# A change to a kernel

A Trainium2 kernel in Tile for eight cores. Each change is traced through the code before it is run; then its result is given, and at the end why.

## The inputs

From the reference program:

~~~python
D_MODEL = 1024
BATCH = 1
SEQ = 1024
DEPTH = 1
CHUNK = 64
HEAD_DIM = 64
RWKV_WIDTH = D_MODEL // 2
RWKV_HEADS = RWKV_WIDTH // HEAD_DIM
SC_WIDTH = D_MODEL // 4
SC_KERNEL = 3
CF_WIDTH = D_MODEL // 4
CF_KERNEL = 31
MIX_WIDTH = RWKV_WIDTH + SC_WIDTH + CF_WIDTH
IN_WIDTH = 3 * RWKV_WIDTH + 3 * SC_WIDTH + 2 * CF_WIDTH
DECAY_RANK = 64
ICLR_RANK = 64
GATE_RANK = 128
FFN_HIDDEN = ((8 * D_MODEL + 3 * 256 - 1) // (3 * 256)) * 256
NORM_EPS = 1e-6
LN_EPS = 1e-5
GN_EPS = 64e-5
kernel_name = "hymba_rwkv7_shortconv_conformer_trunk"
_drawn_inputs = setup_float32
def setup_float32(seed: int = 0) -> dict:
    key = jax.random.key(0)
    ks = iter(jax.random.split(key, 40))
    nrm = lambda shape, s: jax.random.normal(next(ks), shape, jnp.float32) * s
    unif = lambda shape: jax.random.uniform(next(ks), shape, jnp.float32)
    L = DEPTH
    return {
        "x": nrm((BATCH, SEQ, D_MODEL), 1.0),
        "w_in": nrm((L, D_MODEL, IN_WIDTH), D_MODEL ** -0.5),
        "mu_rkv": unif((L, 3 * RWKV_WIDTH)),
        "mu_wag": unif((L, 3, D_MODEL)),
        "w0": nrm((L, RWKV_WIDTH), 0.5),
        "w1": nrm((L, D_MODEL, DECAY_RANK), D_MODEL ** -0.5),
        "w2": nrm((L, DECAY_RANK, RWKV_WIDTH), 0.5 * DECAY_RANK ** -0.5),
        "a0": nrm((L, RWKV_WIDTH), 0.5),
        "a1": nrm((L, D_MODEL, ICLR_RANK), D_MODEL ** -0.5),
        "a2": nrm((L, ICLR_RANK, RWKV_WIDTH), 0.5 * ICLR_RANK ** -0.5),
        "g1": nrm((L, D_MODEL, GATE_RANK), D_MODEL ** -0.5),
        "g2": nrm((L, GATE_RANK, RWKV_WIDTH), GATE_RANK ** -0.5),
        "k_k": 0.85 + nrm((L, RWKV_WIDTH), 0.05),
        "k_a": 1.0 + nrm((L, RWKV_WIDTH), 0.05),
        "r_k": nrm((L, RWKV_HEADS, HEAD_DIM), 0.1),
        "lnx_g": 1.0 + nrm((L, RWKV_WIDTH), 0.05),
        "lnx_b": nrm((L, RWKV_WIDTH), 0.01),
        "sc_conv_w": nrm((L, SC_KERNEL, SC_WIDTH), SC_KERNEL ** -0.5),
        "cf_conv_w": nrm((L, CF_KERNEL, CF_WIDTH), CF_KERNEL ** -0.5),
        "cf_conv_b": nrm((L, CF_WIDTH), 0.01),
        "cf_ln_g": 1.0 + nrm((L, CF_WIDTH), 0.05),
        "cf_ln_b": nrm((L, CF_WIDTH), 0.01),
        "w_o": nrm((L, MIX_WIDTH, D_MODEL), MIX_WIDTH ** -0.5),
        "w_gate": nrm((L, D_MODEL, FFN_HIDDEN), D_MODEL ** -0.5),
        "w_up": nrm((L, D_MODEL, FFN_HIDDEN), D_MODEL ** -0.5),
        "w_down": nrm((L, FFN_HIDDEN, D_MODEL), FFN_HIDDEN ** -0.5),
        "pre_mix_g": 1.0 + nrm((L, D_MODEL), 0.05),
        "post_mix_g": 1.0 + nrm((L, D_MODEL), 0.05),
        "pre_ffn_g": 1.0 + nrm((L, D_MODEL), 0.05),
        "post_ffn_g": 1.0 + nrm((L, D_MODEL), 0.05),
    }
def setup_float32(seed=0):
    import zlib
    import numpy as np
    out = dict(_drawn_inputs(seed))
    spreads = {}
    factors = {'k_k': 64.0,
     'lnx_b': 21.553,
     'cf_conv_b': 7.924,
     'cf_ln_g': 2.705,
     'cf_ln_b': 22.234,
     'w1': 3.142,
     'w2': 3.128,
     'k_a': 3.255,
     'lnx_g': 4.107}
    for name, (base, spread) in spreads.items():
        noise = np.random.default_rng([zlib.crc32(name.encode()), seed]).standard_normal(out[name].shape)
        drawn = base * np.exp(spread * noise) if base else spread * noise
        out[name] = __import__('jax').numpy.asarray(drawn.astype(out[name].dtype))
    for name, factor in factors.items():
        out[name] = (out[name] * factor).astype(out[name].dtype)
    return out
def setup_inputs():
    return {k: jnp.asarray(v).astype(jnp.bfloat16) for k, v in setup_float32(0).items()}
~~~

## The kernel

This version passes the check below. Parts that the changes do not touch are left out, as marked.

~~~python
import numpy as np
import ml_dtypes
from concourse import mybir
from concourse.libnrt import PhysicalAddress, get_dma_mask_from_physical
from concourse.libnrt_rust import logical_to_physical_core_id
import concourse.bass as bass
AF = mybir.ActivationFunctionType
ALU = mybir.AluOpType
BF = mybir.dt.bfloat16
F32 = mybir.dt.float32
AX = mybir.AxisListType
G8 = [list(range(8))]
C8 = ("core_a", "core_b", "hbm")
def input_shard_spec():
    return {
        "w0": (None, C8),
        "a0": (None, C8),
        "k_k": (None, C8),
        "k_a": (None, C8),
        "lnx_g": (None, C8),
        "lnx_b": (None, C8),
        "r_k": (None, C8, None),
# ... lines 23 to 47 left out
    for bs in (16, 32, 64):
# ... lines 49 to 59 left out
def kernel(tc, ins, outs):
    nc = tc.nc
    V, S, PE, PL, SP = nc.vector, nc.scalar, nc.tensor, nc.gpsimd, nc.sync
# ... lines 63 to 69 left out
    pers = tc.alloc_tile_pool(name="pers", bufs=1)
    rw = tc.alloc_tile_pool(name="rw", bufs=1)
    early = tc.alloc_tile_pool(name="early", bufs=1, side="right")
    conv = tc.alloc_tile_pool(name="conv", bufs=1, side="right")
    ps = tc.alloc_tile_pool(name="ps", bufs=6, space=bass.MemoryType.PSUM)
    ps2 = tc.alloc_tile_pool(name="ps2", bufs=2, space=bass.MemoryType.PSUM)
    def T(pool, shape, dt, name, **k):
        return pool.tile(shape, dt, name=name, **k)
    def bank(name):
        return ps.tile([128, 512], F32, name=name, tag="b")
    def bank2(name):
        return ps2.tile([128, 512], F32, name=name, tag="cp")
    def bankb(name):
        return ps.tile([128, 1024], BF, name=name, tag="b")
    S.preload_act_table_set("natural_log_exp_and_others")
    ct = T(pers, [128, tab.shape[1]], BF, "ct")
    def cst(n):
        a, b = off[n]
        return ct[:, a:b]
# ... lines 89 to 108 left out
    for i in range(8):
        t_ = early.tile([128, 1024], BF, name="xt%d" % i)
# ... lines 111 to 141 left out
    def load_wo():
        l_ = [SP.dma_start(out=wo[:, b, :],
                           in_=ins["w_o"][0][0:512, :].rearrange("(R b p) n -> b R p n", b=4, p=16)[b]) for b in range(4)]
        l_ += [SP.dma_start(out=wo[:, 4 + 2 * b:6 + 2 * b, :],
                            in_=ins["w_o"][0][512 + 256 * b:768 + 256 * b, :].rearrange("(a p) n -> p a n", p=128))
               for b in range(2)]
        l_.append(SP.dma_start(out=gpo[:], in_=ins["post_mix_g"][0].partition_broadcast(128)))
        l_.append(SP.dma_start(out=gpf[:], in_=ins["post_ffn_g"][0].partition_broadcast(128)))
        return l_
    def load_wsc(i):
        return SP.dma_start(out=wsc[:, :, i * 256:(i + 1) * 256],
                            in_=w_in[:, 1536 + i * 256:1536 + (i + 1) * 256].rearrange("(a p) n -> p a n", p=128))
    for i in (4, 3, 2, 1, 0):
        load_wsc(i)
    HB = [(i * 512, min(2816, (i + 1) * 512)) for i in range(6)]
    def const1(v, name):
        t_ = T(pers, [128, 1], F32, name)
        V.memset(t_[:], v)
        return t_[:]
# ... lines 161 to 164 left out
    idn = cst("idn")
    pT = T(pers, [128, 128], F32, "pT")
    pTb = T(pers, [128, 32], BF, "pTb")
    def sigmoid(dst, src, shape, name, bias=0.0, pool=rw, scale=-1.0):
        e_ = T(pool, shape, F32, name + "_e")
        S.activation(out=e_[:], in_=src, func=AF.Exp, scale=scale, bias=bias)
        S.activation(out=e_[:], in_=e_[:], func=AF.Ln, bias=1.0)
        S.activation(out=dst, in_=e_[:], func=AF.Exp, scale=-1.0)
# ... lines 173 to 187 left out
    ET = mybir.EngineType
    def norm_sq(i):
        for k in (i, i + 1):
            S.activation(out=junk[:], in_=xt[k][:], func=AF.Square, accum_out=ssx[:, k:k + 1])
        S.activation(out=rsx[:, i:i + 2], in_=ssx[:, i:i + 2], func=AF.Ln, scale=1.0 / 1024, bias=eps_rms)
        S.activation(out=rsx[:, i:i + 2], in_=rsx[:, i:i + 2], func=AF.Exp, scale=-0.5)
    def norm_scale(i):
        for k in (i, i + 1):
            V.tensor_scalar(out=xt[k][:], in0=xt[k][:], scalar1=rsx[:, k:k + 1], scalar2=None, op0=ALU.mult)
    def tr_pair(i):
        bs_ = []
        for k in (i, i + 1):
            b_ = bankb("trx%d" % k)
            for a in range(8):
                PE.transpose(b_[:, a * 128:(a + 1) * 128], xt[k][:, a * 128:(a + 1) * 128], idn)
            bs_.append((k, b_))
        return bs_
    def evac_pair(bs_):
        for k, b_ in bs_:
            V.tensor_copy(out=hT[:, :, 1 + k * 128:1 + (k + 1) * 128], in_=b_[:].rearrange("p (a t) -> p a t", a=8))
    def proj_mm(q, h):
        b_ = bank("pj%d%d" % (q, h))
        for a in range(8):
            for p in range(2):
                rhs = hT[:, a, h * 512 + p * 128:h * 512 + p * 128 + 512].rearrange("p (c t) -> p c t", t=256)[:, :, 0:129]
                PE.matmul(b_[p * 64:(p + 1) * 64, 0:258].rearrange("p (c t) -> p c t", t=129),
                          lhsT=wrkv[:, a, q * 64:(q + 1) * 64], rhs=rhs, start=(a == 0), stop=(a == 7))
        return b_
    def proj_ev(q, h, b_):
        pm = rw.tile([128, 2, 129], BF, name="pm", tag="pm", bufs=2)
        src = b_[:, 0:258].rearrange("p (c t) -> p c t", t=129)
        S.activation(out=pm[:], in_=src, func=AF.Copy, scale=mu_q[q])
        V.scalar_tensor_tensor(out=rkv[q][:, 2 * h:2 * h + 2, :], in0=src[:, :, 1:129], scalar=omu[q],
                               in1=pm[:, :, 0:128], op0=ALU.mult, op1=ALU.add)
    PL_scaled = gpre.unsqueeze(2).to_broadcast([128, 8, 192])
    with tc.manual_schedule(engines={ET.PE, ET.DVE, ET.Activation}):
        V.memset(sso[:], 1.0)
        V.memset(hT[:, :, 0:1], 0.0)
        S.activation(out=junk[:], in_=xo[:], func=AF.Square, accum_out=sso[:, 0:1])
        S.activation(out=junk[0:32, :], in_=xh[:], func=AF.Square, accum_out=sso[0:32, 1:2])
        S.activation(out=rso[:], in_=sso[:], func=AF.Ln, scale=1.0 / 1024, bias=eps_rms)
        S.activation(out=rso[:], in_=rso[:], func=AF.Exp, scale=-0.5)
        b0 = bankb("pr0")
        PE.transpose(b0[:, 0:32], r1[0:32, :], idn[0:32, 0:32])
        V.tensor_copy(out=pTb[:], in_=b0[:, 0:32])
        V.tensor_tensor(out=rso[0:32, 1:2], in0=rso[0:32, 1:2], in1=flag[:], op=ALU.mult)
        V.tensor_scalar(out=xno[:], in0=xo[:], scalar1=rso[:, 0:1], scalar2=None, op0=ALU.mult)
        V.tensor_scalar(out=xnh[:], in0=xh[:], scalar1=rso[0:32, 1:2], scalar2=None, op0=ALU.mult)
        norm_sq(0)
        bo = bankb("tro")
        for a in range(8):
            PE.transpose(bo[:, a * 128:(a + 1) * 128], xno[:, a * 128:(a + 1) * 128], idn)
        bh = bankb("trh")
        for a in range(8):
            PE.transpose(bh[:, a * 32:(a + 1) * 32], xnh[:, a * 128:(a + 1) * 128], idn[0:32, 0:32])
        norm_scale(0)
        V.tensor_tensor(out=hTo[:, :, 32:160], in0=bo[:].rearrange("p (a t) -> p a t", a=8),
                        in1=gpre.unsqueeze(2).to_broadcast([128, 8, 128]), op=ALU.mult)
        V.tensor_tensor(out=hTo[:, :, 0:32], in0=bh[:, 0:256].rearrange("p (a t) -> p a t", a=8),
                        in1=gpre.unsqueeze(2).to_broadcast([128, 8, 32]), op=ALU.mult)
# ... lines 248 to 250 left out
        norm_scale(2)
        b1 = bankb("pr1")
        PE.transpose(b1[:, 0:128], r1[:], idn)
        V.tensor_copy(out=pT[:], in_=b1[:, 0:128])
        evac_pair(t0)
# ... lines 256 to 259 left out
        V.tensor_copy(out=r2[:, 64:128], in_=r2[:, 0:64])
        msend = T(rw, [64, 8, 128], BF, "msend")
        p2 = T(rw, [128, 16], F32, "p2")
        b2_ = bankb("pr2")
        PE.transpose(b2_[:, 0:16], r2[:], idn[0:16, 0:16])
        t4 = tr_pair(4)
        evac_pair(t2)
        norm_sq(6)
        V.tensor_copy(out=p2[:], in_=b2_[:, 0:16])
        mu_q = [p2[:, i:i + 1] for i in range(3)]
        a0_, kk_, ka_, rk_, lg_, lb_ = [p2[:, i:i + 1] for i in (4, 5, 6, 7, 8, 9)]
        p3 = T(rw, [128, 8], F32, "p3")
        for i in range(3):
            V.tensor_scalar(out=p3[:, i:i + 1], in0=mu_q[i], scalar1=-1.0, scalar2=1.0, op0=ALU.mult, op1=ALU.add)
        V.tensor_scalar(out=p3[:, 3:4], in0=a0_, scalar1=-1.0, scalar2=None, op0=ALU.mult)
        V.tensor_scalar(out=p3[:, 4:5], in0=kk_, scalar1=-1.0, scalar2=None, op0=ALU.mult)
        V.tensor_scalar(out=p3[:, 5:6], in0=ka_, scalar1=-1.0, scalar2=1.0, op0=ALU.mult, op1=ALU.add)
        omu = [p3[:, i:i + 1] for i in range(3)]
        na0, nkk, omka = p3[:, 3:4], p3[:, 4:5], p3[:, 5:6]
        pk0 = proj_mm(1, 0)
        norm_scale(6)
        t6 = tr_pair(6)
        evac_pair(t4)
        for q, (w_, o_) in enumerate(((wwa[:, :, 0:64], wwa1[:, :, 0:64]), (wwa[:, :, 64:128], wwa1[:, :, 64:128]),
                                      (wg1[:], wg11[:]))):
            n = 128 if q == 2 else 64
            mu = pTb[:, q * 8:(q + 1) * 8].unsqueeze(2).to_broadcast([128, 8, n])
            (PL if q == 2 else V).tensor_tensor(out=o_, in0=w_, in1=mu, op=ALU.mult)
        evac_pair(t6)
        lh = bank("lh")
        for j, (wA, wB) in enumerate(((wwa, wwa1), (wg1, wg11))):
            o_ = lh[:, j * 128:(j + 1) * 128]
# ... lines 292 to 300 left out
    sigmoid(tw[:], lh[0:64, 0:128], [64, 128], "tw", pool=early, scale=-2.0)
    V.tensor_scalar(out=lsend[0:64, 0, :], in0=tw[:], scalar1=2.0, scalar2=-1.0, op0=ALU.mult, op1=ALU.add)
    V.tensor_copy(out=lsend[64:128, 0, :], in_=lh[64:128, 0:128])
    sigmoid(lsend[:, 1, :], lh[:, 128:256], [128, 128], "tg", pool=early)
# ... lines 305 to 311 left out
    def after(d_, name):
        tc.add_manual_dep(d_.ins, name, mybir.DependencyInfo(mybir.DependencyClass.Sync, mybir.DependencyReason.DATA))
    for d_ in load_wo():
        after(d_, trig)
    proj_ev(1, 1, pk1)
    r_, k_, v_ = [t_[:].rearrange("p i t -> p (i t)") for t_ in rkv]
    def EO(name, dt=BF):
        t_ = T(rw, [128, 512], dt, name)
        return t_
    def eo3(t_):
        return t_.rearrange("p (i t) -> p i t", i=4)
    def lora2(rhs_j, w_, name):
        b2 = bank(name)
        for p in range(2):
            PE.matmul(b2[p * 64:(p + 1) * 64, :].rearrange("p (i t) -> p i t", i=4), lhsT=w_[:],
                      rhs=lall[:, :, rhs_j, :].rearrange("p (i q) t -> p q i t", q=2)[:, p], start=True, stop=True)
        return b2
    def to_tok(src3, name):
        b2 = bankb("tt" + name)
        for i in range(4):
            PE.transpose(b2[:, i * 128:(i + 1) * 128], src3[:, i, :], idn)
        return b2
    Zfs = {}
    for bs in (16, 32, 64):
        Zfs[bs] = T(rw, [128, 8, 128], BF, "Zf%d" % bs)
        PL.memset(Zfs[bs][:], 0.0)
    for j in range(68):
        on_pool = j % 3 == 0
        d_ = (PL if on_pool else V).tensor_scalar(out=dg[:, j, :], in0=idn, scalar1=pT[:, 40 + j:41 + j], scalar2=1.0, op0=ALU.mult, op1=ALU.mult)
        if on_pool:
            tc.add_manual_dep(d_.ins, trig_l, mybir.DependencyInfo(mybir.DependencyClass.NoSync, mybir.DependencyReason.DATA))
    sgc_e = T(conv, [128, 2, 160], F32, "sgc_e")
    uc = T(conv, [128, 2, 160], BF, "uc")
    us = T(conv, [128, 2, 160], BF, "us")
    gbs = T(conv, [128, 2, 128], BF, "gbs")
    scT = T(pers, [128, 2, 128], BF, "scT")
    cfT = T(pers, [128, 2, 128], BF, "cfT")
    cu = T(conv, [128, 2, 128], BF, "cu")
    xq = T(rw, [128, 2, 128], BF, "xq")
    rc = T(rw, [128, 128], F32, "rc")
    cst_ = {}
    def v3c(b2, n):
        return b2[:, 0:2 * n].rearrange("p (c t) -> p c t", c=2)
    def proj(i, cbs=(0, 1)):
        if 0 in cbs:
            cst_[i] = bank2("sc%d" % i)
        b2 = cst_[i]
        for cb_ in cbs:
            for a in range(8):
                PE.matmul(b2[:, cb_ * 160:(cb_ + 1) * 160], lhsT=wsc[:, a, i * 256 + cb_ * 128:i * 256 + cb_ * 128 + 128],
                          rhs=hTo[:, a, :], start=(a == 0), stop=(a == 7))
        return v3c(b2, 160)
    def conv_a():
        S.activation(out=sgc_e[:], in_=v3c(cst_[4], 160), func=AF.Exp, scale=-1.0)
        S.activation(out=sgc_e[:], in_=sgc_e[:], func=AF.Ln, bias=1.0)
        S.activation(out=sgc_e[:], in_=sgc_e[:], func=AF.Exp, scale=-1.0)
    def conv_b():
        V.tensor_tensor(out=uc[:], in0=v3c(cst_[3], 160), in1=sgc_e[:], op=ALU.mult)
    def conv_c():
        S.copy(out=us[:], in_=proj(2))
    def conv_e():
        V.tensor_tensor(out=us[:], in0=v3c(cst_[1], 160), in1=us[:], op=ALU.mult)
    def conv_g():
        S.copy(out=gbs[:], in_=v3c(cst_[0], 160)[:, :, 32:160])
    def conv_h():
        b2 = bank2("cvs")
        for cb_ in range(2):
            for k in range(3):
                PE.matmul(b2[:, cb_ * 128:(cb_ + 1) * 128], lhsT=dg[:, k * 2 + cb_, :], rhs=us[:, cb_, 30 + k:158 + k],
                          start=(k == 0), stop=(k == 2))
        V.tensor_tensor(out=scT[:], in0=v3c(b2, 128), in1=gbs[:], op=ALU.mult)
    cvl = [(cb_, k) for cb_ in range(2) for k in range(31)]
    def conv_i(n):
        if "cvc" not in cst_:
            cst_["cvc"] = bank2("cvc")
        for _ in range(n):
            cb_, k = cvl.pop(0)
            PE.matmul(cst_["cvc"][:, cb_ * 128:(cb_ + 1) * 128], lhsT=dg[:, 6 + k * 2 + cb_, :], rhs=uc[:, cb_, 2 + k:130 + k],
                      start=(k == 0), stop=(k == 30))
    def conv_j():
        for cb_ in range(2):
            S.activation(out=cu[:, cb_, :], in_=cst_["cvc"][:, cb_ * 128:(cb_ + 1) * 128], func=AF.Identity,
                         bias=pT[:, 108 + cb_:109 + cb_])
    def conv_mean(src, name):
        b2 = bank(name)
        for cb_ in range(2):
            PE.matmul(b2[:, 0:128], lhsT=cst("mean"), rhs=src[:, cb_, :], start=(cb_ == 0), stop=(cb_ == 1))
        return b2
    def conv_k(b2):
        V.tensor_tensor(out=xc[:], in0=cu[:], in1=b2[:, 0:128].unsqueeze(1).to_broadcast([128, 2, 128]), op=ALU.subtract)
        S.activation(out=xq[:], in_=xc[:], func=AF.Square)
    def conv_l(b2):
        S.activation(out=rc[:], in_=b2[:, 0:128], func=AF.Ln, bias=eps_ln)
        S.activation(out=rc[:], in_=rc[:], func=AF.Exp, scale=-0.5)
    def conv_m():
        V.tensor_tensor(out=xc[:], in0=xc[:], in1=rc[:].unsqueeze(1).to_broadcast([128, 2, 128]), op=ALU.mult)
    def conv_n():
        for cb_ in range(2):
            V.tensor_scalar(out=xc[:, cb_, :], in0=xc[:, cb_, :], scalar1=pT[:, 110 + cb_:111 + cb_],
                            scalar2=pT[:, 112 + cb_:113 + cb_], op0=ALU.mult, op1=ALU.add)
        S.activation(out=sl_e[:], in_=xc[:], func=AF.Exp, scale=-1.0)
        S.activation(out=sl_e[:], in_=sl_e[:], func=AF.Ln, bias=1.0)
        S.activation(out=sl_e[:], in_=sl_e[:], func=AF.Exp, scale=-1.0)
    def conv_o():
        V.tensor_tensor(out=cfT[:], in0=xc[:], in1=sl_e[:], op=ALU.mult)
    sq, tk, aE2, Bt, k2, Kt = EO("sq"), EO("tk"), EO("aE2"), EO("Bt"), EO("k2"), EO("Kt")
    E1, E2, E3, aa, gg = EO("E1"), EO("E2"), EO("E3"), EO("aa"), EO("gg")
    ri = EO("ri", F32)
    ze = T(rw, [128, 512], F32, "ze")
# ... lines 421 to 425 left out
    AR = T(rw, [128, 4, 256], BF, "AR")
    vt = T(rw, [128, 8, 64], BF, "vt")
    vsum = T(rw, [128, 8], F32, "vsum")
    man = tc.manual_schedule(engines={ET.PE, ET.DVE, ET.Activation})
    man.__enter__()
    S.activation(out=sq[:], in_=k_, func=AF.Square, scale=kk_)
    for h in range(2):
        proj_ev(2, h, proj_mm(2, h))
    ssk = bank("ssk")
    PE.matmul(ssk[:], lhsT=cst("blk"), rhs=sq[:], start=True, stop=True)
    pr = [proj_mm(0, h) for h in range(2)]
    S.activation(out=ri[:], in_=ssk[:], func=AF.Ln)
    for h in range(2):
        proj_ev(0, h, pr[h])
    S.activation(out=ri[:], in_=ri[:], func=AF.Exp, scale=-0.5)
    b_ = to_tok(rkv[2][:], "v")
    b3 = b_[:, 0:512].rearrange("p (c j) -> p c j", j=64)
    V.tensor_reduce(out=vsum[:], in_=b3, axis=AX.X, op=ALU.add)
    V.tensor_scalar(out=vsum[:], in0=vsum[:], scalar1=1.0 / 64, scalar2=None, op0=ALU.mult)
    V.tensor_tensor(out=vt[:], in0=b3, in1=vsum[:].unsqueeze(2).to_broadcast([128, 8, 64]), op=ALU.subtract)
    V.scalar_tensor_tensor(out=tk[:], in0=ri[:], scalar=1e12, in1=k_, op0=ALU.min, op1=ALU.mult)
    zb = bank("zb")
    for c in range(8):
        PE.matmul(zb[:, c * 64:(c + 1) * 64], lhsT=lall[:, c, 0, :], rhs=wz2[:], start=True, stop=False)
        PE.matmul(zb[:, c * 64:(c + 1) * 64], lhsT=cst("one"), rhs=w0z[:], start=False, stop=True)
    S.activation(out=ze[:], in_=zb[:], func=AF.Exp, scale=-1.0)
    S.activation(out=ze[:], in_=ze[:], func=AF.Ln, bias=1.0)
    S.activation(out=sg[:].rearrange("p c j -> p (c j)"), in_=ze[:], func=AF.Exp, scale=-1.0, bias=mhalf)
    ab = lora2(0, wa2, "ab")
    S.activation(out=ae[:], in_=ab[:], func=AF.Exp, scale=-1.0, bias=na0)
    proj(4)
    proj(3)
    cin, cex, dnp = bank("cin"), bank("cex"), bank("dnp")
    for c in range(8):
        p, i = c % 2, c // 2
        PE.matmul(cex[p * 64:(p + 1) * 64, i * 128:(i + 1) * 128], lhsT=sg[:, c, :], rhs=cst("tex"), start=True, stop=True)
    for c in range(8):
        p, i = c % 2, c // 2
        PE.matmul(cin[p * 64:(p + 1) * 64, i * 128:(i + 1) * 128], lhsT=sg[:, c, :], rhs=cst("tin"), start=True, stop=True)
    S.activation(out=ae[:], in_=ae[:], func=AF.Ln, bias=1.0)
    S.activation(out=E3[:], in_=cex[:], func=AF.Exp)
    S.activation(out=aa[:], in_=ae[:], func=AF.Exp, scale=-1.0)
    S.activation(out=E2[:], in_=cin[:], func=AF.Exp, scale=-1.0)
    S.activation(out=E1[:], in_=cin[:], func=AF.Exp)
    hl = cst("hl")
    for c in range(8):
        p, i = c % 2, c // 2
# ... lines 473 to 475 left out
        PE.matmul(o_, lhsT=sg[:, c, :], rhs=hl[:, 1:2], start=(c == 0), stop=True)
    gb = lora2(1, wg2, "gb")
    V.scalar_tensor_tensor(out=AR[:, :, 0:128], in0=eo3(tk[:]), scalar=nkk, in1=eo3(E3[:]), op0=ALU.mult, op1=ALU.mult)
    V.tensor_tensor(out=aE2[:], in0=aa[:], in1=E2[:], op=ALU.mult)
    V.scalar_tensor_tensor(out=Bt[:], in0=tk[:], scalar=kk_, in1=aE2[:], op0=ALU.mult, op1=ALU.mult)
    V.tensor_tensor(out=AR[:, :, 128:256], in0=eo3(r_), in1=eo3(E1[:]), op=ALU.mult)
    S.activation(out=Dn[:], in_=dnp[:, 0:4], func=AF.Exp)
    S.copy(out=gg[:], in_=gb[:])
    Lm = T(rw, [128, 8, 128], BF, "Lm")
    D1 = T(rw, [128, 8, 128], BF, "D1")
    E1m = T(rw, [128, 8, 128], BF, "E1m")
    ArbT = T(rw, [128, 8, 128], BF, "ArbT")
    AKT = T(rw, [128, 8, 2, 128], BF, "AKT")
    Rt = T(rw, [128, 8, 128], BF, "Rt")
    Btok = T(rw, [128, 8, 64], BF, "Btok")
    Ktok = T(rw, [128, 8, 64], BF, "Ktok")
    U = T(rw, [128, 8, 128], BF, "U")
    Tm = T(rw, [128, 8, 128], BF, "Tm")
    D2 = T(rw, [128, 8, 128], BF, "D2")
    E2m = T(rw, [128, 8, 128], BF, "E2m")
    D4 = D1
    Ucs = [T(rw, [128, 8, 16], BF, "Uc%d" % i) for i in range(5)]
    W = T(rw, [128, 8, 128], BF, "W")
    MT = T(rw, [128, 4, 64], BF, "MT")
    ND = T(rw, [128, 4, 64], F32, "ND")
    RW = T(rw, [128, 4, 128], BF, "RW")
    rk2, BG, G2 = EO("rk2"), EO("BG"), EO("G2")
    q = T(rw, [128, 4, 64], BF, "q")
    mrecv = T(pers, [128, 4, 128], BF, "mrecv")
# ... lines 505 to 508 left out
    ym = T(rw, [128, 512], BF, "ym")
    s16 = cst("s16")
    b16 = cst("b16").rearrange("p (b j) -> p b j", j=16).unsqueeze(1)
    suiu = ct[:, off["su"][0]:off["iu"][1]]
    def par4(t_, p, i0=0, i1=4):
        return t_.rearrange("p (i q) t -> p q i t", q=2)[:, p, i0:i1]
    def cb(n, k):
        a = cst(n)
        return a.unsqueeze(1).to_broadcast([128, k, a.shape[1]])
    def level(dst, prods, nm):
        for h in range(2):
            b2 = bank(nm + str(h))
            for i in range(4):
                c = 4 * h + i
                PE.matmul(b2[:, i * 128:(i + 1) * 128], lhsT=prods[0][:, c, :], rhs=prods[1][:, c, :], start=True, stop=True)
            src = b2[:].rearrange("p (i t) -> p i t", i=4)
            V.tensor_copy(out=dst[:, 4 * h:4 * h + 2, :], in_=src[:, 0:2])
            S.copy(out=dst[:, 4 * h + 2:4 * h + 4, :], in_=src[:, 2:4])
    def clevel(dst, l_, src, nm, add):
        b2 = bank(nm)
        for c in range(8):
            o_ = b2[:, c * 16:(c + 1) * 16]
            PE.matmul(o_, lhsT=l_[:, c, :], rhs=s16 if src is None else src[:, c, :], start=True, stop=(add is None))
            if add is not None:
                PE.matmul(o_, lhsT=idn, rhs=s16 if add is True else add[:, c, :], start=False, stop=True)
        S.copy(out=dst[:], in_=b2[:, 0:128].rearrange("p (c j) -> p c j", j=16))
    def fill_g2(p, h):
        rows = slice(p * 64, (p + 1) * 64)
        b2 = bank("g2%d%d" % (p, h))
        for i in range(2):
            PE.matmul(b2[:, i * 256:(i + 1) * 256], lhsT=eo3(Kt[:])[rows, 2 * h + i, :], rhs=AR[rows, 2 * h + i, :], start=True, stop=True)
        o_ = par4(AKT[:].rearrange("p c k t -> p c (k t)"), p, 2 * h, 2 * h + 2)
        S.copy(out=o_, in_=b2[:].rearrange("p (i t) -> p i t", i=2))
        PL.tensor_tensor(out=o_, in0=o_, in1=suiu.unsqueeze(1).to_broadcast([128, 2, 256]), op=ALU.mult)
    def fill_tok(src, dst, name):
        b_ = to_tok(src, name)
        V.tensor_copy(out=dst, in_=b_[:, 0:512].rearrange("p (c j) -> p c j", j=64))
    def mix_part(j0, n):
        for j in range(j0, j0 + 4):
            kb = (4, 5, 6, 7, 0, 1, 2, 3)[j]
            lhs = scT[:, kb - 4, :] if kb in (4, 5) else cfT[:, kb - 6, :] if kb in (6, 7) else mrecv[:, kb, :]
            PE.matmul(mixp[n][:], lhsT=lhs, rhs=wo[:, kb, n * 512:(n + 1) * 512], start=(j == 0), stop=(j == 7))
    def warm(n, name):
        wb = bank(name)
        for _ in range(n):
            PE.matmul(wb[:], lhsT=idn, rhs=ct[:, 0:512], start=True, stop=True)
    def k_parts():
        V.tensor_scalar(out=k2[:], in0=aa[:], scalar1=ka_, scalar2=omka, op0=ALU.mult, op1=ALU.add)
        V.tensor_tensor(out=k2[:], in0=k2[:], in1=k_, op=ALU.mult)
        V.tensor_tensor(out=Kt[:], in0=k2[:], in1=E2[:], op=ALU.mult)
    for p in (1, 0):
        rows = slice(p * 64, (p + 1) * 64)
        b2 = bank("g3%d" % p)
        for i in range(4):
            PE.matmul(b2[:, i * 128:(i + 1) * 128], lhsT=AR[rows, i, 0:128], rhs=eo3(Bt[:])[rows, i, :], start=True, stop=True)
        b23 = b2[:].rearrange("p (i t) -> p i t", i=4)
        S.copy(out=par4(Lm[:], p), in_=b23)
        if p == 0:
            V.tensor_tensor(out=par4(D1[:], p), in0=b23, in1=cb("d16", 4), op=ALU.mult)
        else:
            PL.tensor_tensor(out=par4(D1[:], p), in0=par4(Lm[:], p), in1=cb("d16", 4), op=ALU.mult)
    for p in range(2):
        rows = slice(p * 64, (p + 1) * 64)
        for h in range(2):
            b2 = bank("g1%d%d" % (p, h))
            for i in range(2):
                PE.matmul(b2[:, i * 256:(i + 1) * 256], lhsT=eo3(Bt[:])[rows, 2 * h + i, :], rhs=AR[rows, 2 * h + i, :], start=True, stop=True)
            b23 = b2[:].rearrange("p (i t) -> p i t", i=2)
            V.tensor_tensor(out=par4(E1m[:], p, 2 * h, 2 * h + 2), in0=b23[:, :, 0:128], in1=cb("e16", 2), op=ALU.mult)
            o_ = par4(ArbT[:], p, 2 * h, 2 * h + 2)
            S.copy(out=o_, in_=b23[:, :, 128:256])
            PL.tensor_tensor(out=o_, in0=o_, in1=cb("iu", 2), op=ALU.mult)
    conv_a()
    conv_c()
    k_parts()
    conv_b()
    V.scalar_tensor_tensor(out=rk2[:], in0=r_, scalar=rk_, in1=k2[:], op0=ALU.mult, op1=ALU.mult)
    level(D2, (E1m, D1), "d2")
    level(E2m, (D1, E1m), "e2")
    clevel(Ucs[0], D1, None, "uc1", True)
    proj(1, (0,))
    bon = bank("bon")
    PE.matmul(bon[:], lhsT=cst("blk"), rhs=rk2[:], start=True, stop=True)
    level(D4, (E2m, D2), "d4")
    proj(1, (1,))
    clevel(Ucs[1], D2, Ucs[0], "uc2", Ucs[0])
    conv_e()
    V.tensor_tensor(out=BG[:], in0=bon[:], in1=v_, op=ALU.mult)
    V.scalar_tensor_tensor(out=BG[:], in0=BG[:], scalar=lb_, in1=gg[:], op0=ALU.add, op1=ALU.mult)
    V.tensor_scalar(out=G2[:], in0=gg[:], scalar1=lg_, scalar2=None, op0=ALU.mult)
    fill_g2(0, 0)
    clevel(Ucs[2], D4, Ucs[1], "uc4", Ucs[1])
    proj(0, (0,))
    clevel(Ucs[3], D4, Ucs[2], "uc5", None)
    fill_g2(0, 1)
    proj(0, (1,))
    clevel(Ucs[4], D4, Ucs[3], "uc8", Ucs[2])
    for h in range(4):
        cs = slice(2 * h, 2 * h + 2)
        (PL if h == 3 else V).tensor_tensor(out=U[:, cs].rearrange("p c (b j) -> p c b j", j=16), in1=b16.to_broadcast([128, 2, 8, 16]),
                                            in0=Ucs[4][:, cs].unsqueeze(2).to_broadcast([128, 2, 8, 16]), op=ALU.mult)
    conv_g()
    conv_h()
    b8 = [bankb("t8%d" % h) for h in range(2)]
    for h in range(2):
        for i in range(4):
            PE.transpose(b8[h][:, i * 128:(i + 1) * 128], U[:, 4 * h + i, :], idn)
        S.copy(out=Tm[:, 4 * h:4 * h + 4], in_=b8[h][:, 0:512].rearrange("p (c t) -> p c t", c=4))
    conv_i(12)
    for bs in (16, 32, 64):
        nb = 64 // bs
        Zf = Zfs[bs]
        Zv = Zf[:].rearrange("p c (b q j) -> p c b q j", q=2, j=bs)[:, :, :, 1, :]
        Uo = U[:].rearrange("p c (b q j) -> p c b q j", q=2, j=bs)
        To = Tm[:].rearrange("p c (b q j) -> p c b q j", q=2, j=bs)
        mz = cst("mz%d" % bs).rearrange("p (b j) -> p b j", j=bs).unsqueeze(1).to_broadcast([128, 4, nb, bs])
        for h in range(2):
            cs = slice(4 * h, 4 * h + 4)
            b2 = bank("z%d%d" % (bs, h))
            for i in range(4):
                PE.matmul(b2[:, i * 64:(i + 1) * 64].rearrange("p (b j) -> p b j", j=bs), lhsT=Lm[:, 4 * h + i, :],
                          rhs=Uo[:, 4 * h + i, :, 1, :], start=True, stop=True)
            V.tensor_tensor(out=Zv[:, cs], in0=b2[:, 0:256].rearrange("p (c b j) -> p c b j", b=nb, j=bs), in1=mz, op=ALU.mult)
        conv_i(14 if bs == 64 else 10)
        if bs == 16:
            fill_g2(1, 0)
        if bs == 32:
            fill_g2(1, 1)
            fill_tok(AR[:, :, 0:128], Rt[:, :, 0:64], "a")
        if bs == 64:
            fill_tok(eo3(Bt[:]), Btok[:], "b")
            fill_tok(eo3(Kt[:]), Ktok[:], "k")
        for h in range(2):
            cs = slice(4 * h, 4 * h + 4)
            b3 = bank("du%d%d" % (bs, h))
            for i in range(4):
                c = 4 * h + i
                o_ = b3[:, i * 64:(i + 1) * 64].rearrange("p (b j) -> p b j", j=bs)
                PE.matmul(o_, lhsT=Tm[:, c, :], rhs=Zv[:, c], start=True, stop=False)
                PE.matmul(o_, lhsT=idn, rhs=Uo[:, c, :, 1, :], start=False, stop=True)
            S.copy(out=Uo[:, cs, :, 1, :], in_=b3[:, 0:256].rearrange("p (c b j) -> p c b j", b=nb, j=bs))
        if bs == 64:
            conv_j()
            cm = conv_mean(cu, "cmean")
        if bs < 64:
            for h in range(2):
                cs = slice(4 * h, 4 * h + 4)
                b4 = bank("dt%d%d" % (bs, h))
                for i in range(4):
                    c = 4 * h + i
                    o_ = b4[:, i * 64:(i + 1) * 64].rearrange("p (b j) -> p b j", j=bs)
                    PE.matmul(o_, lhsT=Zf[:, c, :], rhs=To[:, c, :, 0, :], start=True, stop=False)
                    PE.matmul(o_, lhsT=idn, rhs=To[:, c, :, 0, :], start=False, stop=True)
                conv_i(4)
                V.tensor_copy(out=To[:, cs, :, 0, :], in_=b4[:, 0:256].rearrange("p (c b j) -> p c b j", b=nb, j=bs))
    conv.release()
    early.release()
    gup = tc.alloc_tile_pool(name="gup", bufs=1, side="right", reuse_waits="tile")
    og = [T(gup, [128, 8, 512], BF, "og%d" % n) for n in range(2)]
    wgt, wup = [None] * 6, [None] * 6
    for i in range(5, -1, -1):
        for nm, lst in (("w_up", wup), ("w_gate", wgt)):
            lst[i] = gup.tile([128, 8, HB[i][1] - HB[i][0]], BF, name="%s%d" % (nm, i))
    def load_gu(i):
        a, b = HB[i]
        return [SP.dma_start(out=lst[i][:], in_=ins[nm][0][:, a:b].rearrange("(a p) n -> p a n", p=128))
                for nm, lst in (("w_gate", wgt), ("w_up", wup))]
    for i in range(4):
        load_gu(i)
    b_ = bank("akv")
    for c in range(8):
        PE.matmul(b_[:, c * 64:(c + 1) * 64], lhsT=AKT[:, c, 0, :], rhs=vt[:, c, :], start=True, stop=True)
    V.tensor_copy(out=Rt[:, :, 64:128], in_=b_[:].rearrange("p (c j) -> p c j", j=64))
    level(W, (U, Rt), "w")
    conv_k(cm)
    mtb, nbk, rwb = bank("mtb"), bank("nbk"), bank("rwb")
    for c in range(8):
        p, i = c % 2, c // 2
        PE.matmul(mtb[p * 64:(p + 1) * 64, i * 64:(i + 1) * 64], lhsT=W[:, c, 0:64], rhs=Btok[:, c, :], start=True, stop=True)
        if c < 7:
            p, i = (c + 1) % 2, (c + 1) // 2
            o_ = nbk[p * 64:(p + 1) * 64, i * 64:(i + 1) * 64]
            PE.matmul(o_, lhsT=Btok[:, c, :], rhs=W[:, c, 64:128], start=True, stop=False)
            PE.matmul(o_, lhsT=Ktok[:, c, :], rhs=vt[:, c, :], start=False, stop=True)
    for c in range(8):
        p, i = c % 2, c // 2
        PE.matmul(rwb[p * 64:(p + 1) * 64, i * 128:(i + 1) * 128], lhsT=W[:, c, 0:64], rhs=ArbT[:, c, :], start=True, stop=True)
    nb3 = nbk[:, 0:256].rearrange("p (i j) -> p i j", j=64)
    V.tensor_tensor(out=ND[64:128], in0=nb3[64:128], in1=Dn[64:128].unsqueeze(2).to_broadcast([64, 4, 64]), op=ALU.mult)
    V.tensor_copy(out=q[64:128, 0, :], in_=ND[64:128, 0, :])
    V.tensor_tensor(out=MT[:], in0=mtb[:, 0:256].rearrange("p (i j) -> p i j", j=64), in1=cb("eye", 4), op=ALU.add)
    V.tensor_tensor(out=ND[0:64, 1:4], in0=nb3[0:64, 1:4], in1=Dn[0:64, 1:4].unsqueeze(2).to_broadcast([64, 3, 64]), op=ALU.mult)
    def step(c):
        p, i = c % 2, c // 2
        rows = slice(p * 64, (p + 1) * 64)
        cp = bank("cp")
        np_, ni = (c + 1) % 2, (c + 1) // 2
        nrows = slice(np_ * 64, (np_ + 1) * 64)
        PE.matmul(cp[nrows, 0:64], lhsT=MT[rows, i, :], rhs=q[rows, i, :], start=True, stop=True)
        V.scalar_tensor_tensor(out=q[nrows, ni, :], in0=cp[nrows, 0:64], scalar=Dn[nrows, ni:ni + 1],
                               in1=ND[nrows, ni, :], op0=ALU.mult, op1=ALU.add)
    def y_mm(c, ybs):
        p, i = c % 2, c // 2
        rows = slice(p * 64, (p + 1) * 64)
        o_ = ybs[p][:, (i % 2) * 64:(i % 2) * 64 + 64]
        PE.matmul(o_, lhsT=ArbT[:, c, :], rhs=W[:, c, 64:128], start=True, stop=False)
        PE.matmul(o_, lhsT=AKT[:, c, 1, :], rhs=vt[:, c, :], start=False, stop=(c == 0))
        if c > 0:
            PE.matmul(o_, lhsT=RW[rows, i, :], rhs=q[rows, i, :], start=False, stop=True)
    def half(t_, h, p):
        return t_[:, 256 * h:256 * h + 256].rearrange("p (i q j) -> p q i j", q=2, j=64)[:, p]
    def post1(h, ybs):
        for p in range(2):
            S.activation(out=half(ysq, h, p), in_=ybs[p][:, 0:128].rearrange("p (i j) -> p i j", j=64), func=AF.Square)
    def post2(h):
        ss4, rs4 = ssy[:, 4 * h:4 * h + 4], rsy[:, 4 * h:4 * h + 4]
        V.tensor_reduce(out=ss4, in_=ysq[:, 256 * h:256 * h + 256].rearrange("p (c j) -> p c j", j=64), axis=AX.X, op=ALU.add)
        S.activation(out=rs4, in_=ss4, func=AF.Ln, scale=1.0 / 64, bias=eps_gn)
        S.activation(out=rs4, in_=rs4, func=AF.Exp, scale=-0.5)
    def post3(h, ybs):
        rs4 = rsy[:, 4 * h:4 * h + 4]
        for p in range(2):
            V.tensor_tensor(out=half(yn, h, p), in0=ybs[p][:, 0:128].rearrange("p (i j) -> p i j", j=64),
                            in1=rs4.rearrange("p (i q) -> p q i", q=2)[:, p].unsqueeze(2).to_broadcast([128, 2, 64]), op=ALU.mult)
        b2 = bankb("yT%d" % h)
        for i in range(2):
            PE.transpose(b2[:, i * 128:(i + 1) * 128], yn[:, 256 * h + i * 128:256 * h + (i + 1) * 128], idn)
        return b2
    def post4(h, b2):
        hs = slice(256 * h, 256 * h + 256)
        V.tensor_tensor(out=ym[:, hs], in0=b2[:, 0:256], in1=G2[:, hs], op=ALU.mult)
        for p in range(2):
            rows = slice(p * 64, (p + 1) * 64)
            o_ = msend[:].rearrange("p (i q) t -> p q i t", q=2)[:, p, 2 * h:2 * h + 2, :]
            V.tensor_tensor(out=o_, in0=eo3(ym[:])[rows, 2 * h:2 * h + 2, :], in1=eo3(BG[:])[rows, 2 * h:2 * h + 2, :], op=ALU.add)
    yb0 = [bank("yb0%d" % p) for p in range(2)]
    step(1)
    for h in range(2):
        V.tensor_tensor(out=RW[:, 2 * h:2 * h + 2], in0=rwb[:].rearrange("p (i t) -> p i t", i=4)[:, 2 * h:2 * h + 2],
                        in1=AR[:, 2 * h:2 * h + 2, 128:256], op=ALU.add)
    cv = conv_mean(xq, "cvar")
    conv_l(cv)
    y_mm(0, yb0)
    step(2)
    y_mm(1, yb0)
    step(3)
    conv_m()
    y_mm(2, yb0)
    step(4)
    conv_n()
    y_mm(3, yb0)
    post1(0, yb0)
    step(5)
    yb1 = [bank("yb1%d" % p) for p in range(2)]
    y_mm(4, yb1)
    step(6)
    conv_o()
    y_mm(5, yb1)
    post2(0)
    y_mm(6, yb1)
    y_mm(7, yb1)
    post1(1, yb1)
    t0 = post3(0, yb0)
    post2(1)
    post4(0, t0)
    t1 = post3(1, yb1)
    post4(1, t1)
    mixp = [bank2("mix0"), bank2("mix1")]
    mix_part(0, 0)
    mix_part(0, 1)
    with tc.collective(replica_groups=G8, shared_outs=[mrecv[:]], sems=1) as cc:
        (recv,) = cc.sems
        inc = cc.remote_dma_broadcast_einops(mrecv[:], msend[:], remote_sem=recv,
                                             rearrange="R (b p) S c -> S (R p) b c", sizes=dict(b=4, p=16))
        cc.wait_inc(recv, inc, acquire=[mrecv[:]])
        trig = cc.last_trigger.ins.name
    for n in range(2):
        d_ = PL.memset(og[n][:], 0.0)
        tc.add_manual_dep(d_.ins, trig, mybir.DependencyInfo(mybir.DependencyClass.NoSync, mybir.DependencyReason.DATA))
    for i in (4, 5):
        for d_ in load_gu(i):
            after(d_, trig)
    mix_part(4, 0)
# ... lines 792 to 794 left out
    late = tc.alloc_tile_pool(name="late", bufs=1, reuse_waits="tile")
    wdn = []
    for i, (a, b) in enumerate(HB):
        nb = (b - a) // 128
        t_ = late.tile([128, nb, 1024], BF, name="wdn%d" % i)
# ... lines 800 to 802 left out
    def rms_tail(banks, nm):
        ss = T(late, [128, 2], F32, nm + "ss")
        jk = late.tile([128, 2, 512], BF, name=nm + "jk", tag="jk")
        rs = T(late, [128, 1], F32, nm + "rs")
        bs_ = T(late, [128, 1], F32, nm + "bs")
        for n in range(2):
            S.activation(out=jk[:, n, :], in_=banks[n], func=AF.Square, accum_out=ss[:, n:n + 1])
        V.tensor_scalar(out=bs_[:], in0=ss[:, 0:1], scalar1=1.0 / 1024, scalar2=1e-6, op0=ALU.mult, op1=ALU.add)
        S.activation(out=rs[:], in_=ss[:, 1:2], func=AF.Ln, scale=1.0 / 1024, bias=bs_[:])
        S.activation(out=rs[:], in_=rs[:], func=AF.Exp, scale=-0.5)
        return rs
# ... lines 814 to 818 left out
    for n in range(2):
        V.scalar_tensor_tensor(out=tmp[:, n, :], in0=mixp[n][:], scalar=rs[:, 0:1], in1=gpo[:, n * 512:(n + 1) * 512],
                               op0=ALU.mult, op1=ALU.mult)
        V.tensor_tensor(out=x1b[:, n, :], in0=tmp[:, n, :], in1=xo[:, n * 512:(n + 1) * 512], op=ALU.add)
        PL.tensor_tensor(out=x1[:, n, :], in0=tmp[:, n, :], in1=xo[:, n * 512:(n + 1) * 512], op=ALU.add)
    rs = rms_tail([x1b[:, 0, :], x1b[:, 1, :]], "x")
    dgr = T(late, [128, 128], BF, "dgr")
    V.tensor_scalar(out=dgr[:], in0=idn, scalar1=rs[:, 0:1], scalar2=None, op0=ALU.mult)
    h2T = T(late, [128, 8, 128], BF, "h2T")
    gpre2 = pT[:, 32:40]
    for n in range(2):
        b_ = bank("trh2%d" % n)
        for a in range(4):
            PE.matmul(b_[:, a * 128:(a + 1) * 128], lhsT=x1b[:, n, a * 128:(a + 1) * 128], rhs=dgr[:], start=True, stop=True)
        if n == 0:
            V.tensor_tensor(out=h2T[:, 0:4, :], in0=b_[:].rearrange("p (a t) -> p a t", a=4),
                            in1=gpre2[:, 0:4].unsqueeze(2).to_broadcast([128, 4, 128]), op=ALU.mult)
        else:
            V.tensor_tensor(out=h2T[:, 6:8, :], in0=b_[:, 256:512].rearrange("p (a t) -> p a t", a=2),
                            in1=gpre2[:, 6:8].unsqueeze(2).to_broadcast([128, 2, 128]), op=ALU.mult)
            for a in range(2):
                S.activation(out=h2T[:, 4 + a, :], in_=b_[:, a * 128:(a + 1) * 128], func=AF.Copy, scale=gpre2[:, 4 + a:5 + a])
    V.tensor_scalar(out=gpf[:], in0=gpf[:], scalar1=32.0, scalar2=None, op0=ALU.mult)
    man.__exit__(None, None, None)
    fT = T(late, [128, 22, 128], BF, "fT")
    fo = [ps2.tile([128, 512], F32, name="fo%d" % n, tag="cp") for n in range(2)]
    for i, (a, b) in enumerate(HB):
        nb = (b - a) // 128
        gbk, ubk = bank("fg%d" % i), bank("fu%d" % i)
        for wt, bk in ((wgt[i], gbk), (wup[i], ubk)):
            for m in range(nb):
# ... lines 850 to 852 left out
        sf = late.tile([128, 512], F32, name="sf", tag="sf", bufs=2)
        S.activation(out=sf[:, 0:nb * 128], in_=gbk[:, 0:nb * 128], func=AF.Silu)
        V.tensor_tensor(out=fT[:, 4 * i:4 * i + nb, :], in0=ubk[:, 0:nb * 128].rearrange("p (m t) -> p m t", t=128),
                        in1=sf[:, 0:nb * 128].rearrange("p (m t) -> p m t", t=128), op=ALU.mult)
# ... lines 857 to 863 left out
    S.activation(out=fjk[:, 0, :], in_=fo[0][:], func=AF.Square, accum_out=fss[:, 0:1])
    S.activation(out=fjk[:, 1, :], in_=fo[1][:], func=AF.Square, accum_out=fss[:, 1:2])
    V.scalar_tensor_tensor(out=frs[:], in0=fss[:, 0:1], scalar=1024e-6, in1=fss[:, 1:2], op0=ALU.add, op1=ALU.add)
    PL.tensor_tensor(out=frs[:], in0=frs[:], in1=mhalf, op=ALU.pow)
    rs = frs
# ... lines 869 to 872 left out
        V.scalar_tensor_tensor(out=tmf[:, n, :], in0=fo[n][:], scalar=rs[:, 0:1], in1=gpf[:, n * 512:(n + 1) * 512],
                               op0=ALU.mult, op1=ALU.mult)
        V.tensor_tensor(out=ob[:, n, :], in0=tmf[:, n, :], in1=x1[:, n, :], op=ALU.add)
# ... lines 876 to 899 left out
~~~

## The check

Each version is built for the chip and then run in the instruction-level simulator with its race detector on. The run must end, and the outputs must be finite and agree with the reference within bounds. A version can fail by a data race, a semaphore race, a deadlock, NaN or inf, wrong values, a read of memory that it has not written, or a refusal by the build. The simulator fills memory that was never written with NaN and refuses most reads of bytes that still belong to an earlier tile. Tile gives a tile its slot at its first write; tiles of one tag take their slots in the order in which the code first writes them, while other ready work may be reordered; a deadlock over slots is found when the kernel is built.

## Change 1, to the kernel above

~~~diff
--- before.py
+++ after.py
@@ -336,7 +336,7 @@
         Zfs[bs] = T(rw, [128, 8, 128], BF, "Zf%d" % bs)
         PL.memset(Zfs[bs][:], 0.0)
     for j in range(68):
-        on_pool = j % 3 == 0
+        on_pool = j % 5 != 0
         d_ = (PL if on_pool else V).tensor_scalar(out=dg[:, j, :], in0=idn, scalar1=pT[:, 40 + j:41 + j], scalar2=1.0, op0=ALU.mult, op1=ALU.mult)
         if on_pool:
             tc.add_manual_dep(d_.ins, trig_l, mybir.DependencyInfo(mybir.DependencyClass.NoSync, mybir.DependencyReason.DATA))
@@ -346,7 +346,7 @@
     gbs = T(conv, [128, 2, 128], BF, "gbs")
     scT = T(pers, [128, 2, 128], BF, "scT")
     cfT = T(pers, [128, 2, 128], BF, "cfT")
-    cu = T(conv, [128, 2, 128], BF, "cu")
+    cu = T(rw, [128, 2, 128], BF, "cu")
     xq = T(rw, [128, 2, 128], BF, "xq")
     rc = T(rw, [128, 128], F32, "rc")
     cst_ = {}
@@ -552,10 +552,8 @@
         wb = bank(name)
         for _ in range(n):
             PE.matmul(wb[:], lhsT=idn, rhs=ct[:, 0:512], start=True, stop=True)
-    def k_parts():
-        V.tensor_scalar(out=k2[:], in0=aa[:], scalar1=ka_, scalar2=omka, op0=ALU.mult, op1=ALU.add)
-        V.tensor_tensor(out=k2[:], in0=k2[:], in1=k_, op=ALU.mult)
-        V.tensor_tensor(out=Kt[:], in0=k2[:], in1=E2[:], op=ALU.mult)
+    conv_a()
+    conv_b()
     for p in (1, 0):
         rows = slice(p * 64, (p + 1) * 64)
         b2 = bank("g3%d" % p)
@@ -578,21 +576,22 @@
             o_ = par4(ArbT[:], p, 2 * h, 2 * h + 2)
             S.copy(out=o_, in_=b23[:, :, 128:256])
             PL.tensor_tensor(out=o_, in0=o_, in1=cb("iu", 2), op=ALU.mult)
-    conv_a()
-    conv_c()
-    k_parts()
-    conv_b()
-    V.scalar_tensor_tensor(out=rk2[:], in0=r_, scalar=rk_, in1=k2[:], op0=ALU.mult, op1=ALU.mult)
+    proj(2)
+    V.tensor_scalar(out=k2[:], in0=aa[:], scalar1=ka_, scalar2=omka, op0=ALU.mult, op1=ALU.add)
+    V.tensor_tensor(out=k2[:], in0=k2[:], in1=k_, op=ALU.mult)
     level(D2, (E1m, D1), "d2")
     level(E2m, (D1, E1m), "e2")
     clevel(Ucs[0], D1, None, "uc1", True)
+    S.copy(out=us[:], in_=v3c(cst_[2], 160))
+    V.tensor_tensor(out=Kt[:], in0=k2[:], in1=E2[:], op=ALU.mult)
     proj(1, (0,))
-    bon = bank("bon")
-    PE.matmul(bon[:], lhsT=cst("blk"), rhs=rk2[:], start=True, stop=True)
     level(D4, (E2m, D2), "d4")
     proj(1, (1,))
     clevel(Ucs[1], D2, Ucs[0], "uc2", Ucs[0])
     conv_e()
+    V.scalar_tensor_tensor(out=rk2[:], in0=r_, scalar=rk_, in1=k2[:], op0=ALU.mult, op1=ALU.mult)
+    bon = bank("bon")
+    PE.matmul(bon[:], lhsT=cst("blk"), rhs=rk2[:], start=True, stop=True)
     V.tensor_tensor(out=BG[:], in0=bon[:], in1=v_, op=ALU.mult)
     V.scalar_tensor_tensor(out=BG[:], in0=BG[:], scalar=lb_, in1=gg[:], op0=ALU.add, op1=ALU.mult)
     V.tensor_scalar(out=G2[:], in0=gg[:], scalar1=lg_, scalar2=None, op0=ALU.mult)
@@ -607,14 +606,6 @@
         cs = slice(2 * h, 2 * h + 2)
         (PL if h == 3 else V).tensor_tensor(out=U[:, cs].rearrange("p c (b j) -> p c b j", j=16), in1=b16.to_broadcast([128, 2, 8, 16]),
                                             in0=Ucs[4][:, cs].unsqueeze(2).to_broadcast([128, 2, 8, 16]), op=ALU.mult)
-    conv_g()
-    conv_h()
-    b8 = [bankb("t8%d" % h) for h in range(2)]
-    for h in range(2):
-        for i in range(4):
-            PE.transpose(b8[h][:, i * 128:(i + 1) * 128], U[:, 4 * h + i, :], idn)
-        S.copy(out=Tm[:, 4 * h:4 * h + 4], in_=b8[h][:, 0:512].rearrange("p (c t) -> p c t", c=4))
-    conv_i(12)
     for bs in (16, 32, 64):
         nb = 64 // bs
         Zf = Zfs[bs]
@@ -629,13 +620,24 @@
                 PE.matmul(b2[:, i * 64:(i + 1) * 64].rearrange("p (b j) -> p b j", j=bs), lhsT=Lm[:, 4 * h + i, :],
                           rhs=Uo[:, 4 * h + i, :, 1, :], start=True, stop=True)
             V.tensor_tensor(out=Zv[:, cs], in0=b2[:, 0:256].rearrange("p (c b j) -> p c b j", b=nb, j=bs), in1=mz, op=ALU.mult)
-        conv_i(14 if bs == 64 else 10)
         if bs == 16:
+            b8 = [bankb("t8%d" % h) for h in range(2)]
+            for h in range(2):
+                for i in range(4):
+                    PE.transpose(b8[h][:, i * 128:(i + 1) * 128], U[:, 4 * h + i, :], idn)
+                S.copy(out=Tm[:, 4 * h:4 * h + 4], in_=b8[h][:, 0:512].rearrange("p (c t) -> p c t", c=4))
+            conv_g()
+            conv_h()
             fill_g2(1, 0)
+        conv_i(8)
         if bs == 32:
             fill_g2(1, 1)
             fill_tok(AR[:, :, 0:128], Rt[:, :, 0:64], "a")
         if bs == 64:
+            b_ = bank("akv")
+            for c in range(8):
+                PE.matmul(b_[:, c * 64:(c + 1) * 64], lhsT=AKT[:, c, 0, :], rhs=vt[:, c, :], start=True, stop=True)
+            V.tensor_copy(out=Rt[:, :, 64:128], in_=b_[:].rearrange("p (c j) -> p c j", j=64))
             fill_tok(eo3(Bt[:]), Btok[:], "b")
             fill_tok(eo3(Kt[:]), Ktok[:], "k")
         for h in range(2):
@@ -647,9 +649,6 @@
                 PE.matmul(o_, lhsT=Tm[:, c, :], rhs=Zv[:, c], start=True, stop=False)
                 PE.matmul(o_, lhsT=idn, rhs=Uo[:, c, :, 1, :], start=False, stop=True)
             S.copy(out=Uo[:, cs, :, 1, :], in_=b3[:, 0:256].rearrange("p (c b j) -> p c b j", b=nb, j=bs))
-        if bs == 64:
-            conv_j()
-            cm = conv_mean(cu, "cmean")
         if bs < 64:
             for h in range(2):
                 cs = slice(4 * h, 4 * h + 4)
@@ -659,8 +658,11 @@
                     o_ = b4[:, i * 64:(i + 1) * 64].rearrange("p (b j) -> p b j", j=bs)
                     PE.matmul(o_, lhsT=Zf[:, c, :], rhs=To[:, c, :, 0, :], start=True, stop=False)
                     PE.matmul(o_, lhsT=idn, rhs=To[:, c, :, 0, :], start=False, stop=True)
-                conv_i(4)
+                conv_i(3)
                 V.tensor_copy(out=To[:, cs, :, 0, :], in_=b4[:, 0:256].rearrange("p (c b j) -> p c b j", b=nb, j=bs))
+    level(W, (U, Rt), "w")
+    conv_i(len(cvl))
+    conv_j()
     conv.release()
     early.release()
     gup = tc.alloc_tile_pool(name="gup", bufs=1, side="right", reuse_waits="tile")
@@ -675,12 +677,6 @@
                 for nm, lst in (("w_gate", wgt), ("w_up", wup))]
     for i in range(4):
         load_gu(i)
-    b_ = bank("akv")
-    for c in range(8):
-        PE.matmul(b_[:, c * 64:(c + 1) * 64], lhsT=AKT[:, c, 0, :], rhs=vt[:, c, :], start=True, stop=True)
-    V.tensor_copy(out=Rt[:, :, 64:128], in_=b_[:].rearrange("p (c j) -> p c j", j=64))
-    level(W, (U, Rt), "w")
-    conv_k(cm)
     mtb, nbk, rwb = bank("mtb"), bank("nbk"), bank("rwb")
     for c in range(8):
         p, i = c % 2, c // 2
@@ -741,28 +737,29 @@
             rows = slice(p * 64, (p + 1) * 64)
             o_ = msend[:].rearrange("p (i q) t -> p q i t", q=2)[:, p, 2 * h:2 * h + 2, :]
             V.tensor_tensor(out=o_, in0=eo3(ym[:])[rows, 2 * h:2 * h + 2, :], in1=eo3(BG[:])[rows, 2 * h:2 * h + 2, :], op=ALU.add)
+    cm = conv_mean(cu, "cmean")
     yb0 = [bank("yb0%d" % p) for p in range(2)]
     step(1)
     for h in range(2):
         V.tensor_tensor(out=RW[:, 2 * h:2 * h + 2], in0=rwb[:].rearrange("p (i t) -> p i t", i=4)[:, 2 * h:2 * h + 2],
                         in1=AR[:, 2 * h:2 * h + 2, 128:256], op=ALU.add)
+    conv_k(cm)
+    y_mm(0, yb0)
+    step(2)
     cv = conv_mean(xq, "cvar")
     conv_l(cv)
-    y_mm(0, yb0)
-    step(2)
     y_mm(1, yb0)
     step(3)
-    conv_m()
     y_mm(2, yb0)
     step(4)
-    conv_n()
+    conv_m()
     y_mm(3, yb0)
     post1(0, yb0)
     step(5)
+    conv_n()
     yb1 = [bank("yb1%d" % p) for p in range(2)]
     y_mm(4, yb1)
     step(6)
-    conv_o()
     y_mm(5, yb1)
     post2(0)
     y_mm(6, yb1)
@@ -770,6 +767,7 @@
     post1(1, yb1)
     t0 = post3(0, yb0)
     post2(1)
+    conv_o()
     post4(0, t0)
     t1 = post3(1, yb1)
     post4(1, t1)
~~~

### Trace

1. The hunks in order.
   - a: `on_pool = j % 5 != 0` moves `dg[:, j, :]` writes between Pool and DVE.
   - b: `cu` moves from pool `conv` to pool `rw`, 2\*128\*2 = 512 B per partition.
   - c: `k_parts` goes; `conv_a()` and `conv_b()` move ahead of the g3 banks (tag "cp": sc4, sc3).
   - d: `proj(2)` is issued bare. `us` is copied after uc1, `Kt` is later, and `rk2` and `bon` move after `conv_e`.
   - e: `conv_g`, `conv_h` and the t8 transposes move into `bs == 16`, after the z products. `conv_i` counts change. akv moves into `bs == 64`.
   - f: `conv_j` and `conv_mean(cu)` leave the loop. `level(W)`, `conv_i(len(cvl))` and `conv_j()` precede `conv.release()`.
   - g: the old akv, W and `conv_k` block goes.
   - h: cmean, conv_k, cvar, conv_l, conv_m, conv_n and conv_o are respread among the steps.

2. Hunk a. j = 0 goes to DVE, j = 1..4 to Pool, j = 5 to DVE, j = 67 to Pool. That makes 14 on DVE and 54 on Pool. Each j from 0 to 67 is still written once, in its own 128 columns. Operands are `idn` and `pT`, which are SBUF tiles, so the Trainium skill's rule that GpSimd cannot touch PSUM is kept. The added edge only orders a Pool instruction after `trig_l`. Can this close a cycle? The dg writes need only `pT`, `idn` and that trigger, all produced before the new blocks, and zb already consumes `lall`. Later Pool work (D1, ArbT, AKT masks, U for h = 3) is delayed, not made circular.

3. Hunk b. `cu` is written by `conv_j` and read by `conv_mean` and `conv_k`, both now after `conv.release()`. In pool `rw` its bytes do not fall to `gup`, whose tiles take the right side. `rw` grows by 512 B beside `gup`; the full total cannot be formed because lines 63–69, 89–108 and others are left out. The growth is small.

4. The other `conv` tiles. Of those whose allocations are printed, `sgc_e` and `uc` are last read by `conv_b` and `conv_i`; `us` and `gbs` by `conv_h`. All of these are traced before `conv.release()`, as `conv_i(len(cvl))` sits above it. `xq` and `rc` are `rw` tiles. The allocations of `xc` and `sl_e` are left out, and they were used after the release already.

5. Tag "cp", two slots, with PE, DVE and Activation in program order. sc4 takes slot 0, sc3 slot 1. sc2 needs sc4 free: `conv_a`'s first activation is above `proj(2)`. sc1 needs sc3 free: `conv_b` is above. sc0 needs sc2 free: `S.copy(out=us[:], in_=v3c(cst_[2], 160))` stands before `proj(1, (0,))`. cvs needs sc1 free: `conv_e` reads it before. cvc needs sc0 free: `conv_g` stands before the first `conv_i(8)`. mix0 needs cvs free (the scT multiply) and mix1 needs cvc free (`conv_j`). Each reader precedes the writer that needs its slot and waits on nothing after it, so no slot cycle exists here.

6. Values in the short convolution. `us` is written by the S copy, then multiplied in place by `conv_e`, whose sc1 is complete after `proj(1, (1,))`. `conv_h` reads `us` and dg 0..5 afterwards. Neither is touched in between.

7. The `conv_i` count. Pass 16: 8 + 3 + 3 = 14. Pass 32: another 14, making 28. Pass 64: 8, making 36. `len(cvl)` is then 26, total 62 = 2\*31. The pop order is all of cb 0, then cb 1, so cb 1's `start` at item 32 (in pass 64) clears has_written bits only after cb 0 has stopped at item 31. The Trainium skill's PSUM page says `first_mm` clears bits of the bank, not data, so cb 0's finished sum stays. `conv_j` reads after item 62.

8. k2, Kt, rk2. `k2` gets its scale and then `k_`; `Kt` follows before `fill_g2(0, 0)`, its first reader. `rk2` reads finished `k2` and precedes `bon`, which precedes `BG`. On DVE, `conv_e` waits for `proj(1, (1,))`; on PE, `bon` is after that and waits for rk2. No loop. `conv_b` precedes the g1 multiplies and waits only for sc3 and conv_a.

9. Does moving t8 below z change Tm? In pass 16 the z products read U and write only `Zv`. U is first changed by the S copy of du16, after the transposes. Tm is thus the same transpose of the unmodified U, and it is ready before du16 reads it. z160, z161, t80 and t81 each have a reader directly following, on V or S, so they hold no slot across a blocked instruction. `conv_g` on S follows the Tm copies and reads sc0, finished earlier.

10. akv in pass 64 reads `AKT[:, c, 0, :]` for all eight c. Parity 0 was filled before the loop, `fill_g2(1, 0)` in pass 16 and `fill_g2(1, 1)` in pass 32. `Rt[:, :, 0:64]` is filled in pass 32, `Rt[:, :, 64:128]` now in pass 64. `level(W, (U, Rt), "w")` follows the loop, after the last U copies. The dependence of akv on Pool's masks is tracked by Tile, and those masks need only earlier S copies. akv, ttb and ttk have V readers in the same order as their PE writers.

11. Tag "b" at the tail, six slots. First writes run mtb, nbk, rwb, cmean, cp(1), yb00, cp(2), cvar, yb01, cp(3), cp(4), cp(5), yb10, cp(6), yb11, yT0, yT1. Would a fixed rotation lock? cp(5) would follow yb00 by six places, but in the passing code yb10 likewise followed yb00 by six while yb00 was still needed by `post3`; so slots come from whichever is free.

12. Live counts then. At yb00: rwb, cmean, cp(1), yb00 at most, once mtb and nbk are drained by the MT and ND instructions. At cvar: yb00, cp(2), cvar, with rwb and cmean drained by V instructions above step(2)'s multiply. At yb11: three yb banks, cp(6) and itself, five. At yT0 the yb0 pair has been read by `post3(0)`: two yb banks and yT0. Six suffice.

13. The respread LayerNorm chain. cmean needs `cu` from `conv_j`, whose S place is after the W copies and whose PE inputs come before mtb. `conv_k` on V waits for cmean, which PE issues before cp(1). cvar on PE waits for `xq`, which S makes after `conv_k`; both stand before cvar in their own queues. `rc` is made by `conv_l` before `conv_m`, then `conv_n`, then `conv_o` writes `cfT`. `mix_part(0, 0)` and `mix_part(0, 1)` read scT and cfT after `conv_o`. `conv_o` on V waits for `sl_e`, whose S instructions stand before `post2(0)`'s; no later V instruction feeds them.

14. Step recurrence. RW is still written after step(1) and before `y_mm(1)`, its first reader; q, ND and Dn are untouched. Each y group in a yb bank stops before the next `start` there: y_mm(0) ends before y_mm(2). Same arithmetic.

15. Weighing. No race, slot cycle, stale read or changed value follows from the printed lines. The unformed space total, 512 B larger in `rw`, is the remaining doubt. The riskiest new access is `conv_k` reading `cu` after `conv.release()`, closed by `cu = T(rw, [128, 2, 128], BF, "cu")`; next is the akv move, closed by `fill_g2(1, 1)` at pass 32. The forecast is a pass.

Verdict before the run: it passes the check (chance of passing: 86 in 100).

### Result

The version passed the check.

## Why change 1 passed

A near version deadlocked:

~~~text
concourse.bass_interp.DeadlockException: Deadlock detected!
Core 0, ins I-1282, BassTilePoolBoundary (release boundary of pool conv) from kernel.py::665 deadlocked waiting for instruction I-1389, InstMatmult from kernel.py::398 to complete in instruction I-1282
Core 0, ins I-1282, BassTilePoolBoundary (release boundary of pool conv) from kernel.py::665 deadlocked waiting for instruction I-1390, InstMatmult from kernel.py::398 to complete in instruction I-1282
Core 0, ins I-1282, BassTilePoolBoundary (release boundary of pool conv) from kernel.py::665 deadlocked waiting for instruction I-1398, InstTensorTensor from kernel.py::401 to complete in instruction I-1282
[cut]
~~~

From that version to this one (the hunks that bear on the fault; 2 others are left out):

~~~diff
--- before.py
+++ after.py
@@ -347,5 +347,5 @@
     scT = T(pers, [128, 2, 128], BF, "scT")
     cfT = T(pers, [128, 2, 128], BF, "cfT")
-    cu = T(conv, [128, 2, 128], BF, "cu")
+    cu = T(rw, [128, 2, 128], BF, "cu")
     xq = T(rw, [128, 2, 128], BF, "xq")
     rc = T(rw, [128, 128], F32, "rc")
@@ -663,4 +661,7 @@
                 conv_i(3)
                 V.tensor_copy(out=To[:, cs, :, 0, :], in_=b4[:, 0:256].rearrange("p (c b j) -> p c b j", b=nb, j=bs))
+    level(W, (U, Rt), "w")
+    conv_i(len(cvl))
+    conv_j()
     conv.release()
     early.release()
@@ -677,7 +678,4 @@
     for i in range(4):
         load_gu(i)
-    level(W, (U, Rt), "w")
-    conv_i(len(cvl))
-    conv_j()
     mtb, nbk, rwb = bank("mtb"), bank("nbk"), bank("rwb")
     for c in range(8):
~~~

The most fragile place is `conv.release()` against later reads of a `conv` tile. `conv_mean(cu, "cmean")` now stands just before `yb0`, and `conv_k(cm)` after `step(1)`, both after the release. `cu = T(rw, [128, 2, 128], BF, "cu")` takes that tile out of the released pool, and `conv_i(len(cvl))` with `conv_j()` above the release finishes the reads of `uc`.

The near version kept `cu` in `conv` and placed those calls after the release. Its message has I-1282, the release boundary of pool conv, waiting for I-1389 and I-1390, matmuls of one source line, and I-1398, a tensor-tensor. Counting the printed lines, these are two matmuls of `conv_mean` (those of `cmean`, since `cvar` reads `xq`, a tile of `rw`) and the subtract in `conv_k`, all readers of `cu`.

The rule comes from the message: a pool's boundary waits for that pool's accessors even when they are written after it. The return half of the cycle is cut; likely those instructions, or what they need, stand behind the boundary.

A late read alone is not enough. The earlier passing kernel also read `cu` in `conv_k(cm)` after the release, but there `conv_j()` and the mean matmuls came before it. Exactly why that one late read was harmless is not printed.

On a chip. No chip run of this version is shown, and a pass in the simulator leaves that open.

The trace in hindsight. The forecast was right. Steps 3 and 4 decided it: `cu` leaves `conv`, and `uc` is finished before the release. Step 3 guarded against overwritten bytes, whereas the near run shows a boundary waiting for late readers; that hazard was not named, though the same line closes it. Step 15 errs in calling `conv_k`'s read of `cu` after the release a new access: the earlier passing kernel already had `conv_k(cm)` there, and the reads of `cu` newly moved past the release are those of `conv_mean(cu, "cmean")`. Recounted: 14 and 54 writes of `dg`, 512 B, 14 + 14 + 8 + 26 = 62 matmuls, six places from yb00 to cp(5). Step 2 leans on the left-out definition of `trig_l`, step 4 on the left-out pools of `xc` and `sl_e`, and step 11 infers the slot choice from the passing code. The result settles the space doubt and those slot orders for the build and simulator.

To carry over. When work on a pool's tiles is moved past that pool's `release()`, list every later reader and writer of those tiles and check whether the release boundary can wait for them without a cycle; moving the tile to a longer-lived pool removes that wait.
